# A change to a kernel

A Trainium2 kernel in raw Bass. Each change is traced through the code before it is run; then its result is given, and at the end why.

## The inputs

From the reference program:

~~~python
D_MODEL = 1024
BATCH = 1
SEQ = 256
DEPTH = 1
SC_WIDTH = D_MODEL // 4
SC_GROUPS = 4
SC_KERNEL = 3
SB_HEAD_DIM = 64
SB_HEADS = (D_MODEL // 4) // SB_HEAD_DIM
SB_WIDTH = SB_HEADS * SB_HEAD_DIM
SB_BLOCK = 128
SSM_INNER = D_MODEL // 2
SSM_HEAD_DIM = 64
SSM_HEADS = SSM_INNER // SSM_HEAD_DIM
SSM_GROUPS = 2
SSM_STATE = 64
SSM_CONV = 4
SSM_CHUNK = 256
SSM_CONV_DIM = SSM_INNER + 2 * SSM_GROUPS * SSM_STATE
N_BRANCH = 3
FFN_HIDDEN = -(-8 * D_MODEL // (3 * 256)) * 256
NORM_EPS = 1e-6
N_MOD = 6
PROJ_SIZES = (SC_WIDTH, SC_WIDTH, SC_WIDTH,
              SB_WIDTH, SB_WIDTH, SB_WIDTH,
              SSM_INNER, SSM_CONV_DIM, SSM_HEADS,
              D_MODEL, D_MODEL, D_MODEL)
IN_PROJ = sum(PROJ_SIZES)
MIX_WIDTH = D_MODEL
ATTN_WIDTH = MIX_WIDTH // 2
POOL_WIDTH = MIX_WIDTH - ATTN_WIDTH
N_HEADS = 8
HEAD_DIM = ATTN_WIDTH // N_HEADS
DILATED_BRANCHES = ((128, 1), (512, 4), (2048, 16))
MAX_SPAN = 2048
Q_BLOCK = 128
POOL_WINDOWS = (2, 4, 8, 16)
def setup_inputs(seed=0):
    out = dict(first_inputs(seed))
    for name, value in second_inputs(seed + 1).items():
        if name != "x":
            out[name + "_2"] = value
    return out
def setup_inputs(seed=0):
    import zlib
    import numpy as np
    out = dict(_drawn_inputs(seed))
    spreads = {}
    factors = {'ssm_conv_b': 8.0,
     'ssm_d': 6.394,
     'ssm_norm_w': 4.662,
     'b_ada_2': 5.412,
     'norm1_g_2': 5.341,
     'pool_scale_2': 3.599,
     'norm2_g_2': 3.697}
    for name, (base, spread) in spreads.items():
        noise = np.random.default_rng([zlib.crc32(name.encode()), seed]).standard_normal(out[name].shape)
        drawn = base * np.exp(spread * noise) if base else spread * noise
        out[name] = __import__('jax').numpy.asarray(drawn.astype(out[name].dtype))
    for name, factor in factors.items():
        out[name] = (out[name] * factor).astype(out[name].dtype)
    return out
~~~

## The kernel

This version passes the check below. Parts that the changes do not touch are left out, as marked.

~~~python
from contextlib import ExitStack
import numpy as np
import concourse.bass as bass
from concourse import mybir
ALU = mybir.AluOpType
ACT = mybir.ActivationFunctionType
F32 = mybir.dt.float32
F32R = mybir.dt.float32r
U32 = mybir.dt.uint32
X = mybir.AxisListType.X
P = 128
D = 1024
T = 256
NT = T // P
KC = D // P
# ... lines 16 to 19 left out
HEADS = 8
TOPK = 16
# ... lines 22 to 28 left out
EPS = 1e-6
# ... lines 30 to 47 left out
def DONE(kind, j):
    return AT[kind, j] + 1
# ... lines 50 to 57 left out
    else:
        ROW_OF.append(_n if _n < EARLY_ROWS else ROW_OF[row_before(_n)])
    USE_OF.append(ROW_OF[:_n].count(ROW_OF[_n]) + 1)
# ... lines 61 to 66 stand in the diff
                  ("g_post_ffn", 8), ("norm1", 8), ("norm2", 8), ("ssm_b", 6), ("ssm_w", 24), ("sc_w", 6),
                  ("ssm_norm", 4), ("pool_scale", 4), ("ssm_d", 4), ("dt_b", 8), ("a_log", 8), ("w_dt", 64),
                  ("ident", P), ("tri", P), ("ones", P), ("suffix", P),
                  ("pool_w", 512), ("keys", 256), ("sb_keep", 384), ("sb_bias", 384), ("ssm_bias", 384),
                  ("dist", 384), ("count", 384),
                  ("iota", TOPK)):
# ... lines 73 to 75 left out
def build(nc, stream, mod_w, small, x, band, final_g, experts, out):
    with ExitStack() as ctx:
# ... lines 78 to 81 left out
        def sem(name):
            return ctx.enter_context(nc.semaphore(name))
# ... lines 84 to 86 left out
        def cut(t, at, *dims):
            n = int(np.prod(dims))
            v = t[:, at:at + n]
            if len(dims) == 2:
                return v.rearrange("p (a b) -> p a b", a=dims[0])
            if len(dims) == 3:
                return v.rearrange("p (a b c) -> p a b c", a=dims[0], b=dims[1])
            return v
# ... lines 95 to 101 left out
        x_sb = sb("x_sb", NT * D)[:, :].rearrange("p (t d) -> p t d", t=NT)
        xn = sb("xn", NT * D)[:, :].rearrange("p (t d) -> p t d", t=NT)
        hT_flat = sb("hT", KC * T)
        hT = hT_flat[:, :].rearrange("p (k t) -> p k t", k=KC)
        mT_flat = sb("mT", KC * T)
        mT = mT_flat[:, :].rearrange("p (k t) -> p k t", k=KC)
        diag = sb("diag", D)
        gate_row = sb("gate_row", D)
        spare = sb("spare", UNIT)
        scale_row = [areaB[:, 8192:8704], areaB[:, 8704:9216]]
        shift_row = [areaB[:, 9216:9728], areaA[:, 0:512]]
        modT = sb("modT", 96)
        cols = sb("cols", 64)
        stat = sb("stat", 64)
        dtb = sb("dtb", 192)
        ps = ctx.enter_context(nc.psum_tensor("ps", [P, 8, 512], F32))
        BM, BX = 2, 7
        B3 = 3
        def c_(name, a=0, b=None):
            lo, hi = SMALL[name]
            return sm[:, lo + a:(hi if b is None else lo + b)]
# ... lines 123 to 170 left out
        score = [cut(areaA, 4096 + 512 * h, 512) for h in range(HEADS)]
# ... lines 172 to 176 left out
        qh = cut(areaA, 3072, 2, 512)
        spread_w = [cut(mod_sum, n * FEW * P, FEW, P) for n in range(2)]
        final_row = diag[:, :]
# ... lines 180 to 192 left out
        c_in, small_in, late_in, x_in, band_in, final_in = (sem("c_in"), sem("small_in"), sem("late_in"), sem("x_in"),
                                                            sem("band_in"), sem("final_in"))
        w_in = [sem(f"w_in{s}") for s in range(RING)]
        unit_done = sem("unit_done")
        dve_step, act_step = sem("dve_step"), sem("act_step")
        c_silu = sem("c_silu")
        sq_sum, mean_sq, root = sem("sq_sum"), sem("mean_sq"), sem("root")
        xn_ready, x_T, col_ready, hT_act, hT_dve = (sem("xn_ready"), sem("x_T"), sem("col_ready"), sem("hT_act"),
                                                    sem("hT_dve"))
        evac = sem("evac")
        diag_ready, row_mm, row_ready = sem("diag_ready"), sem("row_mm"), sem("row_ready")
# ... lines 204 to 215 left out
        res_done = sem("res_done")
# ... lines 217 to 220 left out
        at_s, at_max, at_exp, at_p, at_T, at_pT, at_pv, at_o = (
            sem("at_s"), sem("at_max"), sem("at_exp"), sem("at_p"), sem("at_T"), sem("at_pT"), sem("at_pv"),
            sem("at_o"))
# ... lines 224 to 229 stand in the diff
            sem("rows_open"), sem("row_used"), sem("dot_done"), sem("gelu_done"),
            sem("spread_ready"), sem("weigh_step"), sem("y_done"), sem("pool_go"))
        out_ready, out_done = sem("out_ready"), sem("out_done")
# ... lines 233 to 238 left out
        class Steps:
# ... lines 240 to 244 left out
            def wait(self, back=0):
                self.eng.wait_ge(self.s, self.n - back)
        block = ctx.enter_context(nc.Block())
        @block.sync
        def _(sp):
            n_c, n_late = SMALL["c2"][1], SMALL["pool_w"][0]
            sp.dma_start(sm[:, 0:n_c], small[:, 0:n_c]).then_inc(c_in, 16)
            for m in range(MOD_EARLY):
                sp.dma_start(mod_place(m), mod_w[m]).then_inc(mod_arrived(m)[0], 16)
                if m == 1:
                    sp.dma_start(x_sb, x).then_inc(x_in, 16)
# ... lines 256 to 260 left out
            def load(i, s, split):
# ... lines 262 to 264 left out
                else:
                    sp.wait_ge(unit_done, RING * i + (s - RING + 1))
# ... lines 267 to 282 left out
            sp.dma_start(out[0:P, :], xn[:, 0, :]).then_inc(out_done, 16)
            for b in range(2):
                sp.wait_ge(out_ready, 2 + b)
                sp.dma_start(out[P:2 * P, 512 * b:512 * b + 512], xn[:, 1, 512 * b:512 * b + 512]).then_inc(out_done, 16)
            sp.wait_ge(out_done, 48)
        @block.tensor
        def _(pe):
            mm = nc.tensor.matmul
            def arrived(kind, j):
                u = AT[kind, j]
                pe.wait_ge(w_in[u % RING], 16 * (u // RING + 1))
                return slot[u % RING]
            def mod_sum_over_partitions(m, columns=None):
                for b in range(2):
                    o = columns[b] if columns else ps[:, BM, 2 * m + b:2 * m + b + 1]
                    at = T * sum_place(m) + b * P
# ... lines 299 to 307 left out
            def gemm_T(w, bank, rhs, new=None):
                for b in range(2):
                    for k in range(KC):
                        if new is not None and b == 0:
                            hT_chunk(new, k)
                        at = (b * KC + k) * P
                        last = mm(ps[:, bank, b * T:(b + 1) * T], w[:, at:at + P], rhs[:, k, :],
                                  start=(k == 0), stop=(k == KC - 1))
                return last
# ... lines 317 to 326 left out
            def gemm3_T(w, bank, new=None):
                for b in range(2):
                    for k in range(KC):
                        if new is not None and b == 0:
                            hT_chunk(new, k)
                        at = (b * KC + k) * P
# ... lines 333 to 336 left out
            def bank_free():
                n = evacs[0]
                evacs[0] += 1
                if n >= 2:
                    pe.wait_ge(evac, n - 1)
                return n % 2
            def proj_T(kind, j):
                w = arrived(kind, j)
                gemm_T(w, bank_free(), hT, 0 if (kind, j) == ("xbc", 0) else None).then_inc(unit_done, 1)
            def transposes(n):
                for t in range(NT):
                    pe.wait_ge(xn_ready, NT * n + t + 1)
                    for k in range(KC):
                        last = nc.tensor.transpose(ps[:, B3 + k // 2, (k % 2) * T + t * P:(k % 2) * T + (t + 1) * P],
                                                   xn[:, t, k * P:(k + 1) * P], c_("ident"))
                        if t == NT - 1 and k % 2:
                            last.then_inc(x_T, 1)
            def hT_chunk(n, k):
                m = 2 * (k // 4) + k % 2 + 1
                if k // 2 % 2:
                    pe.wait_ge(hT_dve, 4 * n + m)
                elif n in (1, 2):
# ... lines 359 to 371 stand in the diff
                for t in range(NT):
                    for k in range(4):
                        kk = 4 * (j % 2) + k
                        last = mm(ps[:, bank + t, :], lhs[:, kk, t * P:(t + 1) * P], w[:, 512 * k:512 * k + 512],
                                  start=(kk == (4 if late_first else 0)), stop=(kk == (3 if late_first else KC - 1)),
                                  skip_group_check=late_first)
                last.then_inc(unit_done, 1)
# ... lines 379 to 384 left out
            for t in range(NT):
                for k in range(KC):
# ... lines 387 to 399 left out
            last.then_inc(unit_done, 1)
# ... lines 401 to 407 left out
            pe.wait_ge(evac, 8)
# ... lines 409 to 415 left out
            for j in range(12):
# ... lines 417 to 437 left out
                if j == 5:
# ... lines 439 to 443 left out
                    mm(acs[:, 8:16], c_("tri"), dtb[:, 24:32], start=False, stop=True).then_inc(acs_col_mm, 1)
                if j == 6:
                    pe.wait_ge(acs_read, 1)
                    pe.wait_ge(sb_att, 1)
                    pe.wait_ge(evac, 9)
                    for h in range(4):
# ... lines 450 to 452 left out
                        last = mm(o[:, P:T], v1[:, 1, 64 * h:64 * h + 64], sba[:, h, T:T + P], start=False, stop=True,
                                  skip_group_check=True)
# ... lines 455 to 457 left out
                    for h in range(8):
                        o = ps[:, B3 + h // 2, (h % 2) * T:(h % 2) * T + T]
                        mm(o, a_rep[:, h, :], sm[:, lo:lo + T], start=True, stop=True)
                        last = mm(o[:, P:T], a_rep[:, 8 + h, :], c_("tri"), start=False, stop=True,
                                  skip_group_check=True)
# ... lines 463 to 471 left out
                if j == 8:
                    pe.wait_ge(w_ready, 16)
                    for h in range(8):
# ... lines 475 to 478 left out
                        last = mm(o[:, P:T], x_tok[:, 1, 64 * h:64 * h + 64], decay[:, h, T:T + P], start=False, stop=True,
                                  skip_group_check=True)
# ... lines 481 to 495 left out
            for j in range(4):
# ... lines 497 to 502 left out
                at = 0
# ... lines 504 to 518 left out
            def down(w, first, final):
                for f in range(2):
                    for t in range(NT):
                        for n in range(2):
                            cols_f = slice(f * D + 512 * n, f * D + 512 * n + 512)
                            last = mm3(ps[:, B3 + 2 * n + t, :],
                                       [v[:, f, t * P:(t + 1) * P] for v in (hid_h, hid_l)],
                                       [v[:, cols_f] for v in w], first and f == 0, final and f == 1,
                                       skip_group_check=True)
# ... lines 528 to 556 left out
            pe.wait_ge(res_done, 2)
# ... lines 558 to 560 left out
            for j in range(4):
                w = parts("qk2", j)
                if j >= 2:
                    pe.wait_ge(evac, 23 + j - 1)
                gemm3_T(w, j % 2, 2 if j == 0 else None).then_inc(unit_done, 1)
            def token_major(kind, bank):
                for j in range(2):
# ... lines 568 to 573 left out
                    last.then_inc(unit_done, 1)
            token_major("v2", B3)
            def att_scores(b):
                pe.wait_ge(evac, 29)
# ... lines 578 to 587 left out
            def att_transposes(b):
                pe.wait_ge(at_p, b + 1)
                if b == 0:
                    pe.wait_ge(evac, 31)
# ... lines 592 to 594 left out
                for n in range(4):
                    for m in range(3):
                        at = 384 * n + P * m
                        last = nc.tensor.transpose(flat[:, at:at + P], pnrm[:, n, P * m:P * m + P], c_("ident"))
                last.then_inc(at_T, 1)
            def att_values(b):
# ... lines 601 to 603 left out
                else:
                    pe.wait_ge(row_ready, 6)
                for n in range(4):
# ... lines 607 to 610 left out
                    last = mm(o[:, P:T], v2[:, 1, 64 * h:64 * h + 64], pT[:, n, T:384], start=False, stop=True,
                              skip_group_check=True)
                last.then_inc(at_pv, 1)
            att_scores(0)
            pe.wait_ge(res_done, 4)
# ... lines 616 to 621 left out
            for g in range(4):
                o = ps[:, g // 2, (g % 2) * T:(g % 2) * T + T]
                mm(o, u2[:, 0, g * P:(g + 1) * P], band_sb[:, 0, g, :], start=True, stop=True)
                last = mm(o[:, P:T], u2[:, 1, g * P:(g + 1) * P], band_sb[:, 1, g, P:T], start=False, stop=True,
                          skip_group_check=True)
            last.then_inc(pool_mm, 1)
            pe.wait_ge(pool_ev, 1)
            for g in range(4):
                last = mm(ps[:, g // 2, (g % 2) * T:(g % 2) * T + T], c_("pool_w", g * P, (g + 1) * P),
# ... lines 631 to 635 left out
            wide("wo2", 1, mT, True)
            pe.wait_ge(at_o, 1)
            broadcast_row(3)
            wide("wo2", 3, mT, True)
# ... lines 640 to 649 stand in the diff
                    pe.wait_ge(row_ready, 12)
                if h >= 2:
                    pe.wait_ge(s_ready, h - 1)
                for t in range(NT):
                    for p in range(2):
                        last = mm(ps[:, (BM, BX)[h % 2], (2 * t + p) * P:(2 * t + p + 1) * P],
                                  qh[:, h % 2, p * T + t * P:p * T + (t + 1) * P], c_("keys", p * P, (p + 1) * P),
                                  start=True, stop=True)
                last.then_inc(s_mm, 1)
            def head_scores(h):
# ... lines 660 to 669 stand in the diff
                t = g % GROUPS // (GROUPS // NT)
                for n in range(FEW * g, FEW * g + FEW):
                    pe.wait_ge(spread_ready, n + 1)
                    first, final = n in (0, TOPK), n >= EXPERTS_EACH - 2 * TOPK and n % TOPK == TOPK - 1
                    for b in range(2):
                        last = mm(ps[:, B3 + 2 * t + b, :], spread_w[n // FEW % 2][:, n % FEW, :],
                                  row[ROW_OF[n]][:, D + 512 * b:D + 512 * b + 512], start=first, stop=final)
                        if n == EXPERTS_EACH - 1:
# ... lines 678 to 684 stand in the diff
                expert_sum(2 * h - 7)
                head_scores(h)
            expert_sum(8)
            sub_scores(HEADS - 1)
# ... lines 689 to 691 left out
        def _(act):
            step = Steps(act, act_step)
            A = nc.scalar.activation
            def squares(n, source, outs):
                for m, (s, o) in enumerate(zip(source, outs)):
                    A(o, s, ACT.Square, accum_out=stat[:, 8 * (n % 4) + m:8 * (n % 4) + m + 1]).then_inc(sq_sum, 1)
            def residual_squares(n, m):
                for t in range(NT):
                    act.wait_ge(res_done, NT * (n - 1) + t + 1)
                    A(xn[:, t, :], x_sb[:, t, :], ACT.Square, accum_out=stat[:, 8 * (m % 4) + t:8 * (m % 4) + t + 1])\
                        .then_inc(sq_sum, 1)
            def square_root(n, w):
                act.wait_ge(mean_sq, n + 1)
                A(stat[:, 32 + 2 * (n % 8):32 + 2 * (n % 8) + w], stat[:, 48 + 2 * (n % 8):48 + 2 * (n % 8) + w],
                  ACT.Sqrt).then_inc(root, 1)
            def hT_part(n):
                for k in (0, 1, 4, 5):
                    act.wait_ge(x_T, KC // 2 * n + k // 2 + 1)
                    src = ps[:, B3 + k // 2, (k % 2) * T:(k % 2) * T + T]
                    act.wait_ge(col_ready, (1, 3, 4, 8)[n])
                    scale, bias = (cols[:, c + k:c + k + 1] for c in (16 * n, 16 * n + 8))
# ... lines 713 to 718 stand in the diff
                A(dst, src, func, scale=scale).then_inc(evac, 1)
            def split_hi(u, i=0):
                act.wait_ge(w_in[u % RING], i * 16 + 16 * (u // RING + 1))
# ... lines 722 to 731 stand in the diff
            act.wait_ge(x_in, 16)
            squares(0, [x_sb[:, t, :] for t in range(NT)], [xn[:, t, :] for t in range(NT)])
            square_root(0, 2)
            act.wait_ge(small_in, 16)
            A(dtb[:, 32:40], c_("a_log"), ACT.Exp).then_inc(a_exp, 1)
            hT_part(0)
# ... lines 738 to 745 left out
            A(dtb[:, 64:80], dtb[:, 48:64], ACT.Exp, scale=-1.0).then_inc(dt_exp, 1)
            act.wait_ge(dt_one, 1)
            A(dtb[:, 96:112], dtb[:, 80:96], ACT.Ln).then_inc(dt_log, 1)
# ... lines 749 to 756 left out
            step.wait()
            step(A(sbl, sbl, ACT.Exp, scale=-1.0))
            step.wait()
            A(sbl, sbl, ACT.Ln, bias=1.0).then_inc(sb_log, 1)
            for b in range(6):
                act.wait_ge(conv_done, b + 1)
                A(xbc[:, b, :], xbc[:, b, :], ACT.Silu, bias=c_("ssm_b", b, b + 1)).then_inc(xbc_ready, 1)
# ... lines 764 to 766 left out
            for j in range(12):
                copy_out("gl", j, gates[:, 2 * j:2 * j + 2, :], func=ACT.Sigmoid, bank=n % 2)
                n += 1
                if j == 4:
                    act.wait_ge(sb_arg, 1)
                    A(sba, sba, ACT.Exp).then_inc(sb_att, 1)
                    for t in range(NT):
                        act.wait_ge(xs_T, t + 1)
                        A(x_tok[:, t, :], ps[:, BX, :], ACT.Identity).then_inc(x_tok_ready, 1)
                if j == 6:
                    act.wait_ge(sb_out, 1)
                    A(yb, ps[:, BX, :].rearrange("p (b t) -> p b t", b=2), ACT.Identity).then_inc(sb_y, 1)
# ... lines 779 to 783 left out
                if j == 9:
                    act.wait_ge(yms, 1)
                    A(ysq[:, 0:2, :], ysq[:, 0:2, :], ACT.Sqrt).then_inc(yroot, 1)
# ... lines 787 to 790 left out
            act.wait_ge(unit_done, DONE("wo", 3))
# ... lines 792 to 798 left out
            for f in range(2):
                act.wait_ge(unit_done, DONE("gu", f))
                A(sg[:, f, :], ps[:, f, 0:T], ACT.Silu).then_inc(silu_done, 1)
                split_hi(SPLIT0 + 3 + f)
            with act.Fori(1, PAIRS) as i:
                for f in range(2):
                    act.wait_ge(unit_done, 3 * i + (AT["gu", 2 + f] - 3 + 1))
                    act.wait_ge(hid_ready, 2 * i + (f - 1))
                    A(sg[:, f, :], ps[:, f, 0:T], ACT.Silu).then_inc(silu_done, 1)
# ... lines 808 to 812 left out
            act.wait_ge(unit_done, DONE("dn", PAIRS - 1))
# ... lines 814 to 825 left out
            def token_major(kind, dst, bank):
                act.wait_ge(unit_done, DONE(kind, 1))
                for t in range(NT):
                    A(dst[:, t, :], ps[:, bank + t, :], ACT.Identity).then_inc(evac, 1)
            token_major("v2", v2, B3)
            def att_exp(b):
                act.wait_ge(at_max, b + 1)
                for n in range(4):
                    for t, (lo, hi) in enumerate(((0, P), (P, 384))):
                        A(pnrm[:, n, lo:hi], pexp[:, n, lo:hi], ACT.Exp, scale=0.125,
                          bias=stat[:, 4 * t + n:4 * t + n + 1]).then_inc(at_exp, 1)
            def pT_copy(b):
# ... lines 838 to 840 left out
                A(pT, flat_ps[:, 0:1536].rearrange("p (a b) -> p a b", a=4), ACT.Identity).then_inc(at_pT, 1)
# ... lines 842 to 846 left out
            row_copy(2, gate_halves)
# ... lines 848 to 853 left out
            A(pooled, flat_ps[:, 0:1024].rearrange("p (a b) -> p a b", a=4), ACT.Identity).then_inc(pool_ev, 1)
            act.wait_ge(pool_out, 1)
            for g in range(4):
                A(mT[:, 4 + g, :], flat_ps[:, g * T:(g + 1) * T], ACT.Identity,
                  scale=c_("pool_scale", g, g + 1)).then_inc(act_step if g < 3 else pool_y, 1)
            step.n += 3
# ... lines 860 to 869 stand in the diff
            def head_copy(h):
                act.wait_ge(unit_done, DONE("wq", h))
# ... lines 872 to 880 stand in the diff
                act.wait_ge(top_v, n + 1)
                v = gate_h[0][:, n, :] if n < 2 else gate_h[(n - 1) % 2]
                A(v, v, ACT.Exp).then_inc(top_exp, 1)
            def gelu(g):
                size = 2 if g < HEADS * GROUPS - 1 else 1
# ... lines 886 to 892 stand in the diff
            head_copy(3)
            gate_exp(1)
            for g in range(HEADS * GROUPS):
                gelu(g)
                if g in (2, 4, 6, 8):
                    head_copy(4 + (g - 2) // 2)
                if g == 9:
                    score_copy(HEADS - 1)
                if g % GROUPS == 5 and g // GROUPS < HEADS - 1:
                    gate_exp(g // GROUPS + 2)
# ... lines 903 to 915 stand in the diff
            def load_mods(m0, m1):
                with pool.Fori(m0 // 2, m1 // 2) as i:
# ... lines 918 to 958 left out
            for u in range(AT["dn", PAIRS - 1], AT["qk2", 2]):
                split_lo(u)
# ... lines 961 to 972 stand in the diff
                    pool.wait_ge(row_used, row_before(n) + 1)
                pool.indirect_dma_start(row[ROW_OF[n]], None, experts,
# ... lines 975 to 977 left out
        def _(dve):
            V = nc.vector
            step = Steps(dve, dve_step)
            def rstd(n, pieces):
                need = {0: 2, 1: 6, 2: 8, 3: 12, 4: 14, 5: 16, 6: 18}[n]
                dve.wait_ge(sq_sum, need)
                src = stat[:, 8 * (n % 4):8 * (n % 4) + 2]
                if pieces == 2:
                    step(V.tensor_tensor(stat[:, 8 * (n % 4) + 4:8 * (n % 4) + 6], src,
                                         stat[:, 8 * (n % 4) + 2:8 * (n % 4) + 4], ALU.add))
                    step.wait()
                    src = stat[:, 8 * (n % 4) + 4:8 * (n % 4) + 6]
                V.tensor_scalar(stat[:, 48 + 2 * (n % 8):50 + 2 * (n % 8)], src, 1.0 / D, EPS, ALU.mult, ALU.add)\
                    .then_inc(mean_sq, 1)
                dve.wait_ge(root, n + 1)
                r = stat[:, 32 + 2 * (n % 8):34 + 2 * (n % 8)]
                step(V.reciprocal(r, r))
                step.wait()
                return r
            def normalise(n, r):
                for t in range(NT):
                    V.tensor_scalar(xn[:, t, :], x_sb[:, t, :], r[:, t:t + 1], None, ALU.mult).then_inc(xn_ready, 1)
            def hT_part(n):
                dve.wait_ge(col_ready, (1, 3, 4, 8)[n])
                for k in (2, 3, 6, 7):
                    dve.wait_ge(x_T, KC // 2 * n + k // 2 + 1)
                    src = ps[:, B3 + k // 2, (k % 2) * T:(k % 2) * T + T]
                    scale, bias = (cols[:, c + k:c + k + 1] for c in (16 * n, 16 * n + 8))
                    ins = V.tensor_scalar(hT[:, k, :], src, scale, bias, ALU.mult, ALU.add)
                    if n in (1, 2):
                        step(ins)
                        step(V.tensor_scalar(hT_h[:, k, :], src, scale, bias, ALU.mult, ALU.add))
                        step.wait()
                        ins = V.tensor_tensor(hT_l[:, k, :], hT[:, k, :], hT_h[:, k, :].bitcast(F32), ALU.subtract)
                    ins.then_inc(hT_dve, 1)
            def mod_products(places, first, vec, wait_for):
                o = [mod_sum[:, n * T:(n + 1) * T] for n in (first, first + 1)]
                for k in range(KC):
                    for n in range(2):
# ... lines 1017 to 1019 left out
                        else:
                            wait_for(1 if k < KC - 1 or n == 0 else 0)
# ... lines 1022 to 1032 left out
            def mod_units(m0, m1):
                for m in range(m0, m1, 2):
# ... lines 1035 to 1041 left out
                    for ins in mod_products([mod_place(m), mod_place(m + 1)], sum_place(m), vec, step.wait):
                        step(ins)
            def modulation(m0, m1):
                dve.wait_ge(mod_used, m1)
                V.tensor_tensor(modT[:, 2 * m0:2 * m1], ps[:, BM, 2 * m0:2 * m1], c_("mod_b", 2 * m0, 2 * m1),
                                ALU.add).then_inc(mod_read, 1)
# ... lines 1048 to 1050 left out
            def spread(n, vec):
                if n:
                    dve.wait_ge(row_mm, 2 * n)
                V.tensor_tensor(diag3, ident8, vec.unsqueeze(2).to_broadcast([P, 8, P]), ALU.mult)\
                    .then_inc(diag_ready, 1)
            def residual(n, r, rows):
                dve.wait_ge(row_ready, rows)
                for t in range(NT):
                    for b in (t, NT + t):
                        lo = 512 * (b // 2)
                        src = ps[:, B3 + b, :]
                        if r is None:
                            step(V.tensor_tensor(xn[:, t, lo:lo + 512], src, gate_row[:, lo:lo + 512], ALU.mult))
                        else:
                            step(V.scalar_tensor_tensor(out=xn[:, t, lo:lo + 512], in0=src, scalar=r[:, t:t + 1],
                                                        in1=gate_row[:, lo:lo + 512], op0=ALU.mult, op1=ALU.mult))
                    step.wait()
                    V.tensor_tensor(x_sb[:, t, :], x_sb[:, t, :], xn[:, t, :], ALU.add).then_inc(res_done, 1)
# ... lines 1069 to 1244 left out
            with dve.Fori(1, PAIRS) as i:
                split_lo(SPLIT0 + 5 - 3, i)
                dve.wait_ge(unit_done, 3 * i + (AT["dn", 0] - 3 + 1))
# ... lines 1248 to 1263 left out
            step.wait()
            V.tensor_copy(cols[:, 40:48], modT[:, 48:56]).then_inc(col_ready, 1)
            spread(1, modT[:, 40:48])
            residual(1, rstd(3, 2), 4)
            dve.wait_ge(res_done, 4)
# ... lines 1269 to 1273 left out
            V.scalar_tensor_tensor(out=modT[:, 80:88], in0=modT[:, 80:88], scalar=1.0, in1=c_("norm2"),
                                   op0=ALU.add, op1=ALU.mult).then_inc(col_ready, 2)
            dve.wait_ge(col_ready, 6)
            V.tensor_copy(cols[:, 48:56], modT[:, 80:88]).then_inc(col_ready, 1)
            V.tensor_copy(cols[:, 56:64], modT[:, 72:80]).then_inc(col_ready, 1)
            for b in range(2):
# ... lines 1280 to 1289 left out
                step.wait()
# ... lines 1291 to 1294 left out
                step.wait()
                V.tensor_scalar(mx, stat[:, 8:16], -0.125, None, ALU.mult).then_inc(at_max, 1)
# ... lines 1297 to 1300 left out
                step.wait()
                for t, (lo, hi) in enumerate(((0, P), (P, 384))):
                    step(V.tensor_reduce(stat[:, 16 + 4 * t:20 + 4 * t], pnrm[:, :, lo:hi], X, ALU.add))
                step.wait()
                step(V.reciprocal(stat[:, 16:24], stat[:, 16:24]))
                step.wait()
                for t, (lo, hi) in enumerate(((0, P), (P, 384))):
                    ins = V.tensor_tensor(pnrm[:, :, lo:hi], pnrm[:, :, lo:hi],
                                          stat[:, 16 + 4 * t:20 + 4 * t].unsqueeze(2).to_broadcast([P, 4, hi - lo]),
                                          ALU.mult)
                    if t == 0:
                        step(ins)
                step.wait()
                ins.then_inc(at_p, 1)
# ... lines 1315 to 1326 stand in the diff
                n_step[0] += 1
            def settled():
                dve.wait_ge(route_step, n_step[0])
            def top16(values, spare, out_v, out_i):
# ... lines 1331 to 1341 left out
                settled()
                for q in lists:
# ... lines 1344 to 1350 stand in the diff
                top16([sc4[:, q, :] for q in lists], [rest[:, q, :] for q in lists],
                      [sv[:, q, :] for q in lists], [si[:, q, :] for q in lists])
                own(V.tensor_copy(sif[:, 2 * t:2 * t + 2, :], si[:, 2 * t:2 * t + 2, :]))
                own(V.tensor_tensor(cand[:, t, :].rearrange("p (i j) -> p i j", i=TOPK),
                                    sv[:, 2 * t, :].unsqueeze(2).to_broadcast([P, TOPK, TOPK]),
                                    sv[:, 2 * t + 1, :].unsqueeze(1).to_broadcast([P, TOPK, TOPK]), ALU.add))
                settled()
            def route_pairs(h, t):
                part = slice(TOPK * t, TOPK * (t + 1))
                top16([cand[:, t, :]], [cand_rest[:, t, :]], [tv[:, t, :]], [ti[:, part]])
                halves = ((ALU.logical_shift_right, 4), (ALU.bitwise_and, 15))
                for p, (op, by) in enumerate(halves):
# ... lines 1363 to 1379 left out
                at = NT * TOPK * h + TOPK * t
                V.scalar_tensor_tensor(out=idx[:, at:at + TOPK], in0=pick[0][:, part], scalar=float(P),
                                       in1=pick[1][:, part], op0=ALU.mult, op1=ALU.add).then_inc(idx_ready, 1)
# ... lines 1383 to 1388 left out
            def normalise_gates(n):
                z = stat[:, 0:1 if n < 2 else NT]
                dve.wait_ge(top_exp, n + 1)
                V.tensor_reduce(z, gate_of(n), X, ALU.add).then_inc(weigh_step, 1)
                dve.wait_ge(weigh_step, n * 3 + 1)
                V.reciprocal(z, z).then_inc(weigh_step, 1)
# ... lines 1395 to 1398 left out
            def dot_product(n):
                t = n // TOPK % NT
                u = row[ROW_OF[n]][:, 0:D]
                dve.wait_ge(row_in[ROW_OF[n]], 16 * USE_OF[n])
                V.tensor_tensor_reduce(u, u, xn[:, t, :], 1.0, 0.0, ALU.mult, ALU.add,
                                       now[n // FEW % 4][:, n % FEW:n % FEW + 1]).then_inc(dot_done, 1)
            def spread_weight(n):
                t, h, r = n // TOPK % NT, n // (NT * TOPK), n % FEW
# ... lines 1407 to 1409 left out
                V.tensor_scalar(spread_w[n // FEW % 2][:, r, :], c_("ident"), act_now[n // FEW % 4][:, r:r + 1],
                                gate_h[h % 2][:, t, n % TOPK:n % TOPK + 1], ALU.mult, ALU.mult)\
# ... lines 1412 to 1418 stand in the diff
                        step(V.tensor_tensor(half, half, rows[b], op))
                    step.wait()
            def last_residual(t, b):
                half = slice(512 * b, 512 * b + 512)
                step(V.tensor_tensor(y_tmp[:, half], ps[:, B3 + 2 * t + b, :], gate_row[:, half], ALU.mult))
                step.wait()
                ins = V.tensor_tensor(x_sb[:, t, half], x_sb[:, t, half], y_tmp[:, half], ALU.add)
                if t == 1 or b == 1:
                    ins.then_inc(res_done, 1)
# ... lines 1428 to 1430 left out
            route_keys(0, 0)
            route_pairs(0, 0)
# ... lines 1433 to 1438 stand in the diff
            less_maximum(1)
            dot_product(2)
# ... lines 1441 to 1445 left out
            for g in range(1, HEADS * GROUPS - 1):
# ... lines 1447 to 1462 left out
                elif k == 5:
                    dve.wait_ge(row_ready, 12)
                    dve.wait_ge(row_used, EXPERTS_EACH - TOPK)
                    last_residual(0, 0)
                    last_residual(0, 1)
                elif k == 6:
                    dve.wait_ge(sq_sum, 17)
                    V.tensor_scalar(stat[:, 60:61], stat[:, 16:17], 1.0 / D, EPS, ALU.mult, ALU.add)\
                        .then_inc(mean_sq, 1)
            last = EXPERTS_EACH - FEW
            dot_product(last)
            for n in range(last + 1, EXPERTS_EACH):
                dot_product(n)
# ... lines 1476 to 1482 stand in the diff
                                   op0=ALU.mult, op1=ALU.mult).then_inc(out_ready, 1)
            for b in range(2):
                dve.wait_ge(y_done, b + 1)
                last_residual(1, b)
            dve.wait_ge(sq_sum, 19)
# ... lines 1488 to 1494 stand in the diff
                half = slice(512 * b, 512 * b + 512)
                V.scalar_tensor_tensor(out=xn[:, 1, half], in0=x_sb[:, 1, half], scalar=stat[:, 45:46],
                                       in1=final_row[:, half], op0=ALU.mult, op1=ALU.mult).then_inc(out_ready, 1)
def _cols(v):
    return np.asarray(v).reshape(-1, P).T
def _t_units(w):
    w = w.reshape(KC, P, -1, 2, P).transpose(2, 1, 3, 0, 4)
# ... lines 1502 to 1505 left out
def _pair_blocks(w):
    k = w.shape[0] // P
    return w.reshape(k, P, KC // 2, 2, P).transpose(2, 1, 3, 0, 4).reshape(KC // 2, P, -1)
def _mod_units(w):
    return w.reshape(KC, P, -1, T).transpose(2, 1, 0, 3).reshape(-1, P, UNIT)
def _constants():
    p, c = np.arange(P)[:, None], np.arange(P)[None, :]
    key, wide = np.arange(P)[:, None], np.arange(T)[None, :]
# ... lines 1514 to 1531 left out
def kernel(**inputs):
# ... lines 1533 to 1542 left out
    at = np.cumsum([0, 768, 256, 256, 256, 512, 768, 8, 3072])
# ... lines 1544 to 1592 left out
~~~

## The check

Each version is built for the chip and then run in the instruction-level simulator with its race detector on. The run must end, and the outputs must be finite and agree with the reference within bounds. A version can fail by a data race, a semaphore race, a deadlock, NaN or inf, wrong values, a read of memory that it has not written, or a refusal by the build. The simulator fills memory that was never written with NaN and refuses most reads of bytes that still belong to an earlier tile.

## Change 1, to the kernel above

~~~diff
--- before.py
+++ after.py
@@ -61,6 +61,7 @@
 def gelus_through(n):
     last = EXPERTS_EACH - FEW
     return n // 2 + 1 if n < last else last // 2 + n - last + 1
+HT_LAST = 12
 SMALL = {}
 _at = 0
 for _name, _n in (("c", 8), ("c2", 8), ("mod_b", 96), ("g_pre_mix", 8), ("g_pre_ffn", 8), ("g_post_mix", 8),
@@ -224,6 +225,8 @@
         at_read = sem("at_read")
         pool_mm, pool_ev, pool_out, pool_y = sem("pool_mm"), sem("pool_ev"), sem("pool_out"), sem("pool_y")
         s_mm, s_ready = sem("s_mm"), sem("s_ready")
+        wo2_first, q_first_mm, q_first, s_first_mm, s_first = (sem("wo2_first"), sem("q_first_mm"), sem("q_first"),
+                                                               sem("s_first_mm"), sem("s_first"))
         top_v, top_exp, idx_ready = sem("top_v"), sem("top_exp"), sem("idx_ready")
         row_in = [sem(f"row_in{r}") for r in range(ROWS)]
         rows_open, row_used, dot_done, gelu_done, spread_ready, weigh_step, y_done, pool_go = (
@@ -359,13 +362,15 @@
                     pe.wait_ge(hT_lo, 4 * (n - 1) + m)
                 else:
                     pe.wait_ge(hT_act, 4 * n + m)
+            def broadcast_half(n, h):
+                pe.wait_ge(diag_ready, n + 1)
+                if 2 * n + h > 0:
+                    pe.wait_ge(row_ready, 2 * n + h)
+                mm(ps[:, BX, :], c_("ones"), diag[:, 512 * h:512 * h + 512], start=True, stop=True)\
+                    .then_inc(row_mm, 1)
             def broadcast_row(n):
                 for h in range(2):
-                    pe.wait_ge(diag_ready, n + 1)
-                    if 2 * n + h > 0:
-                        pe.wait_ge(row_ready, 2 * n + h)
-                    mm(ps[:, BX, :], c_("ones"), diag[:, 512 * h:512 * h + 512], start=True, stop=True)\
-                        .then_inc(row_mm, 1)
+                    broadcast_half(n, h)
             def wide(kind, j, lhs, late_first=False):
                 w = arrived(kind, j)
                 bank = B3 + 2 * (j // 2)
@@ -640,10 +645,50 @@
             pe.wait_ge(row_ready, 8)
             att_values(1)
             pe.wait_ge(at_o, 2)
-            wide("wo2", 0, mT, True)
-            broadcast_row(4)
-            wide("wo2", 2, mT, True)
-            transposes(3)
+            wo2_rest = [arrived("wo2", 0), arrived("wo2", 2)]
+            def wo2_tile(t, n):
+                for k in range(4):
+                    last = mm(ps[:, B3 + 2 * n + t, :], mT[:, k, t * P:(t + 1) * P],
+                              wo2_rest[n][:, 512 * k:512 * k + 512], start=False, stop=(k == 3), skip_group_check=True)
+                return last
+            wo2_tile(0, 0)
+            wo2_tile(0, 1).then_inc(wo2_first, 1)
+            wo2_tile(1, 0).then_inc(unit_done, 1)
+            wo2_tile(1, 1).then_inc(unit_done, 1)
+            def transposes_of(t):
+                pe.wait_ge(xn_ready, NT * 3 + t + 1)
+                for k in range(KC):
+                    last = nc.tensor.transpose(ps[:, B3 + t + 2 * (k // 4), (k % 4) * P:(k % 4 + 1) * P],
+                                               xn[:, t, k * P:(k + 1) * P], c_("ident"))
+                    if k % 4 == 3:
+                        last.then_inc(x_T, 2)
+            def first_query(t):
+                w = arrived("wq", 0)
+                for b in range(2):
+                    for k in range(KC):
+                        if b == 0:
+                            pe.wait_ge(hT_act, HT_LAST + KC * t + k + 1)
+                        at = (b * KC + k) * P
+                        last = mm(ps[:, 0, b * T + t * P:b * T + (t + 1) * P], w[:, at:at + P],
+                                  hT[:, k, t * P:(t + 1) * P], start=(k == 0), stop=(k == KC - 1))
+                return last
+            def first_scores(t):
+                for p in range(2):
+                    last = mm(ps[:, BM, (2 * t + p) * P:(2 * t + p + 1) * P],
+                              qh[:, 0, p * T + t * P:p * T + (t + 1) * P], c_("keys", p * P, (p + 1) * P),
+                              start=True, stop=True)
+                return last
+            transposes_of(0)
+            first_query(0).then_inc(q_first_mm, 1)
+            pe.wait_ge(q_first, 1)
+            first_scores(0).then_inc(s_first_mm, 1)
+            broadcast_half(4, 0)
+            transposes_of(1)
+            broadcast_half(4, 1)
+            first_query(1).then_inc(unit_done, 1)
+            pe.wait_ge(evac, 32)
+            pe.wait_ge(s_first, 1)
+            first_scores(1).then_inc(s_mm, 1)
             def sub_scores(h):
                 pe.wait_ge(evac, 31 + h + 1)
                 if h == 1:
@@ -660,10 +705,9 @@
                 w = arrived("wq", h)
                 if h >= 2:
                     pe.wait_ge(evac, 31 + h - 1)
-                gemm_T(w, h % 2, hT, 3 if h == 0 else None).then_inc(unit_done, 1)
-                if h == 0:
-                    sub_scores(0)
-                    broadcast_row(5)
+                gemm_T(w, h % 2, hT).then_inc(unit_done, 1)
+                if h in (1, 2):
+                    broadcast_half(5, h - 1)
                 if h >= 2:
                     sub_scores(h - 1)
             def expert_sum(g):
@@ -678,7 +722,7 @@
                             last.then_inc(y_done, 1)
                     if n < EXPERTS_EACH - 1:
                         last.then_inc(row_used, 1)
-            for h in range(4):
+            for h in range(1, 4):
                 head_scores(h)
             for h in range(4, HEADS):
                 expert_sum(2 * h - 8)
@@ -713,6 +757,12 @@
                     A(hT[:, k, :], src, ACT.Identity, scale=scale, bias=bias).then_inc(hT_act, 1)
                     if n in (1, 2):
                         A(hT_h[:, k, :], src, ACT.Identity, scale=scale, bias=bias).then_inc(hTh_act, 1)
+            def hT_tile(t):
+                act.wait_ge(col_ready, 8)
+                for k in range(KC):
+                    act.wait_ge(x_T, KC // 2 * (3 + t) + 2 * (k // 4) + 2)
+                    A(hT[:, k, t * P:(t + 1) * P], ps[:, B3 + t + 2 * (k // 4), (k % 4) * P:(k % 4 + 1) * P],
+                      ACT.Identity, scale=cols[:, 48 + k:49 + k], bias=cols[:, 56 + k:57 + k]).then_inc(hT_act, 1)
             def copy_out(kind, j, dst, func=ACT.Identity, scale=1.0, bank=0, w=512):
                 act.wait_ge(unit_done, DONE(kind, j))
                 src = ps[:, bank, :].rearrange("p (b t) -> p b t", b=2)
@@ -722,10 +772,12 @@
                 if u >= SPLIT0 + RING:
                     act.wait_ge(unit_done, i * RING + (u - RING + 1))
                 A(w_hi[u % RING], slot[u % RING], ACT.Identity).then_inc(hi_ready, 1)
+            def half_copy(n, h, half):
+                act.wait_ge(row_mm, 2 * n + h + 1)
+                A(half, ps[:, BX, :], ACT.Identity).then_inc(row_ready, 1)
             def row_copy(n, halves):
                 for h in range(2):
-                    act.wait_ge(row_mm, 2 * n + h + 1)
-                    A(halves[h], ps[:, BX, :], ACT.Identity).then_inc(row_ready, 1)
+                    half_copy(n, h, halves[h])
             gate_halves = [gate_row[:, 0:512], gate_row[:, 512:1024]]
             act.wait_ge(c_in, 16)
             A(cols[:, 48:64], c_("c", 0, 16), ACT.Silu).then_inc(c_silu, 1)
@@ -860,10 +912,26 @@
             pT_copy(1)
             row_copy(3, scale_row)
             o_copy(1)
-            row_copy(4, shift_row)
-            residual_squares(3, 5)
-            square_root(5, 2)
-            hT_part(3)
+            A(stat[:, 46:47], c_("ones", 0, 1), ACT.Sqrt)
+            for t in range(NT):
+                act.wait_ge(res_done, 5 + t)
+                A(xn[:, t, :], x_sb[:, t, :], ACT.Square, accum_out=stat[:, 8 + t:9 + t]).then_inc(sq_sum, 1)
+                act.wait_ge(mean_sq, 6 + t)
+                A(stat[:, 42 + t:43 + t], stat[:, 58 + t:59 + t], ACT.Sqrt).then_inc(root, 1)
+                if t == 0:
+                    hT_tile(0)
+                    act.wait_ge(q_first_mm, 1)
+                    A(cut(qh[:, 0, :], 0, 2, T)[:, :, 0:P], cut(ps[:, 0, :], 0, 2, T)[:, :, 0:P], ACT.Identity)\
+                        .then_inc(q_first, 1)
+                    act.wait_ge(s_first_mm, 1)
+                    A(score[0][:, 0:T], ps[:, BM, 0:T], ACT.Identity).then_inc(s_first, 1)
+                    half_copy(4, 0, shift_row[0])
+            hT_tile(1)
+            half_copy(4, 1, shift_row[1])
+            act.wait_ge(unit_done, DONE("wq", 0))
+            A(cut(qh[:, 0, :], 0, 2, T)[:, :, P:T], cut(ps[:, 0, :], 0, 2, T)[:, :, P:T], ACT.Identity).then_inc(evac, 1)
+            act.wait_ge(s_mm, 1)
+            A(score[0][:, T:2 * T], ps[:, BM, T:2 * T], ACT.Identity).then_inc(s_ready, 1)
             def score_copy(h):
                 act.wait_ge(s_mm, h + 1)
                 A(score[h], ps[:, (BM, BX)[h % 2], :], ACT.Identity).then_inc(s_ready, 1)
@@ -872,9 +940,8 @@
                 if h >= 2:
                     act.wait_ge(s_mm, h - 1)
                 A(qh[:, h % 2, :], ps[:, h % 2, :], ACT.Identity).then_inc(evac, 1)
-                if h == 0:
-                    score_copy(0)
-                    row_copy(5, gate_halves)
+                if h in (1, 2):
+                    half_copy(5, h - 1, gate_halves[h - 1])
                 if h >= 2:
                     score_copy(h - 1)
             def gate_exp(n):
@@ -886,7 +953,6 @@
                 for r in range(0, FEW, size):
                     act.wait_ge(dot_done, FEW * g + r + size)
                     A(act_now[g % 4][:, r:r + size], now[g % 4][:, r:r + size], ACT.Gelu).then_inc(gelu_done, 1)
-            head_copy(0)
             head_copy(1)
             gate_exp(0)
             head_copy(2)
@@ -903,13 +969,13 @@
                 if g == HEADS * GROUPS - 2:
                     act.wait_ge(res_done, NT * 3 + 1)
                     A(xn[:, 0, :], x_sb[:, 0, :], ACT.Square, accum_out=stat[:, 16:17]).then_inc(sq_sum, 1)
-            act.wait_ge(mean_sq, 7)
+            act.wait_ge(mean_sq, 8)
             A(stat[:, 44:45], stat[:, 60:61], ACT.Sqrt).then_inc(root, 1)
             for b in range(2):
                 act.wait_ge(res_done, NT * 3 + 2 + b)
                 A(xn[:, 1, 512 * b:512 * b + 512], x_sb[:, 1, 512 * b:512 * b + 512], ACT.Square,
                   accum_out=stat[:, 18 + b:19 + b]).then_inc(sq_sum, 1)
-            act.wait_ge(mean_sq, 8)
+            act.wait_ge(mean_sq, 9)
             A(stat[:, 45:46], stat[:, 61:62], ACT.Sqrt).then_inc(root, 1)
         @block.gpsimd
         def _(pool):
@@ -961,12 +1027,13 @@
             hT_split(2)
             for u in range(AT["qk2", 2], SPLIT0 + SPLITS):
                 split_lo(u)
-            pool.wait_ge(row_mm, 12)
-            pool.dma_start(final_row[:, :], final_g).then_inc(final_in, 16)
             pool.wait_ge(rows_open, 1)
             for n in range(EXPERTS_EACH):
                 if n % TOPK == 0:
                     pool.wait_ge(idx_ready, n // TOPK + 1)
+                if n == NT * TOPK:
+                    pool.wait_ge(row_mm, 12)
+                    pool.dma_start(final_row[:, :], final_g).then_inc(final_in, 16)
                 if n == LATE_AT:
                     pool.wait_ge(unit_done, DONE("wq", HEADS - 1))
                 if row_before(n) >= 0:
@@ -1315,12 +1382,25 @@
             dve.wait_ge(col_ready, 6)
             spread(3, modT[:, 80:88])
             spread(4, modT[:, 72:80])
-            dve.wait_ge(unit_done, DONE("wo2", 2))
-            residual(2, None, 6)
-            dve.wait_ge(res_done, 6)
-            spread(5, modT[:, 88:96])
-            normalise(3, rstd(5, 1))
-            hT_part(3)
+            dve.wait_ge(row_ready, 6)
+            for t in range(NT):
+                if t == 0:
+                    dve.wait_ge(wo2_first, 1)
+                else:
+                    dve.wait_ge(unit_done, DONE("wo2", 2))
+                for n in range(2):
+                    step(V.tensor_tensor(xn[:, t, 512 * n:512 * n + 512], ps[:, B3 + 2 * n + t, :],
+                                         gate_row[:, 512 * n:512 * n + 512], ALU.mult))
+                step.wait()
+                V.tensor_tensor(x_sb[:, t, :], x_sb[:, t, :], xn[:, t, :], ALU.add).then_inc(res_done, 1)
+                dve.wait_ge(sq_sum, 15 + t)
+                V.tensor_scalar(stat[:, 58 + t:59 + t], stat[:, 8 + t:9 + t], 1.0 / D, EPS, ALU.mult, ALU.add)\
+                    .then_inc(mean_sq, 1)
+                dve.wait_ge(root, 6 + t)
+                r = stat[:, 42 + t:43 + t]
+                step(V.reciprocal(r, r))
+                step.wait()
+                V.tensor_scalar(xn[:, t, :], x_sb[:, t, :], r, None, ALU.mult).then_inc(xn_ready, 1)
             n_step = [0]
             def own(ins):
                 ins.then_inc(route_step, 1)
@@ -1344,7 +1424,9 @@
                     own(V.max_index(out_i[q][:, 8:16], out_v[q][:, 8:16], spare[q]))
                 settled()
             def route_keys(h, t):
-                if t == 0:
+                if h == 0 and t == 0:
+                    dve.wait_ge(s_first, 1)
+                else:
                     dve.wait_ge(s_ready, h + 1)
                 sc4 = score[h].rearrange("p (q n) -> p q n", q=4)
                 lists = range(2 * t, 2 * t + 2)
@@ -1412,7 +1494,7 @@
                     .then_inc(spread_ready, 1)
             def scale_shift(t):
                 dve.wait_ge(row_ready, 10)
-                dve.wait_ge(x_T, 4 * KC // 2)
+                dve.wait_ge(x_T, KC // 2 * (4 + t))
                 for rows, op in ((scale_row, ALU.mult), (shift_row, ALU.add)):
                     for b in range(2):
                         half = xn[:, t, 512 * b:512 * b + 512]
@@ -1433,6 +1515,7 @@
             less_maximum(0)
             scale_shift(0)
             route_keys(0, 1)
+            spread(5, modT[:, 88:96])
             dot_product(0)
             dot_product(1)
             route_pairs(0, 1)
@@ -1476,7 +1559,7 @@
                 spread_weight(n - 1)
             spread_weight(EXPERTS_EACH - 1)
             dve.wait_ge(final_in, 16)
-            dve.wait_ge(root, 7)
+            dve.wait_ge(root, 8)
             step(V.reciprocal(stat[:, 44:45], stat[:, 44:45]))
             step.wait()
             V.scalar_tensor_tensor(out=xn[:, 0, :], in0=x_sb[:, 0, :], scalar=stat[:, 44:45], in1=final_row,
@@ -1488,7 +1571,7 @@
             step(V.tensor_tensor(stat[:, 17:18], stat[:, 18:19], stat[:, 19:20], ALU.add))
             step.wait()
             V.tensor_scalar(stat[:, 61:62], stat[:, 17:18], 1.0 / D, EPS, ALU.mult, ALU.add).then_inc(mean_sq, 1)
-            dve.wait_ge(root, 8)
+            dve.wait_ge(root, 9)
             step(V.reciprocal(stat[:, 45:46], stat[:, 45:46]))
             step.wait()
             for b in range(2):
~~~

### Trace

1. Hunks in order.
- `HT_LAST = 12` and five new semaphores.
- PE: `broadcast_row` is split into halves. The last two wo2 units become `wo2_tile` (banks 3 to 6). New `transposes_of`, `first_query` (bank 0) and `first_scores` (bank BM=2) follow. `head_scores` loses h=0, and row 5 moves into h=1 and h=2.
- ACT: `hT_tile`, `half_copy`, a per-tile square/root sequence with a stray Sqrt to `stat[:, 46:47]`, and split copies of `qh` and `score[0]`. Final `mean_sq` waits become 8 and 9.
- Pool: the `final_row` DMA moves to n == 32.
- DVE: per-tile residual and normalise, `route_keys` wait, `scale_shift` count, `spread(5)` moved, root waits 8 and 9.

2. wo2. `wide(...,True)` for j=1,3 opened banks 3+t and 5+t with kk 4..7. `wo2_tile(t, n)` writes `B3 + 2 * n + t` from `mT[:, k]`, k 0..3, `start=False, stop=(k == 3)`: the same sums. Does the first `unit_done` free a slot too soon? It sits on `wo2_tile(1, 0)`, the last reader of wo2 0. The second sits on the last reader of wo2 2. The Trainium skill's TensorE page says matmuls complete in program order, so both are sound, and the total stays two.

3. DVE against PE on PSUM. `wo2_first` means banks 3 and 5 are finished. DVE reads those while PE writes 4 and 6. For t=1 DVE waits for `DONE("wo2", 2)` and reads 4 and 6. PE meanwhile may run `transposes_of(0)` into 3 and 5, after `xn_ready` 7, which follows DVE's reads of them. `transposes_of(1)` writes 4 and 6 after `xn_ready` 8. No bank has two engines at once.

4. Counts of the norm.
- `rstd` for n=0..4 leaves `mean_sq`=5, `root`=5, `sq_sum`=14, `res_done`=4.
- t=0: `res_done` 5, `sq_sum` 15, `mean_sq` 6, `root` 6.
- t=1: 6, 16, 7, 7.
- The final stages reach `mean_sq` 8 and 9 and `root` 8 and 9, as edited; `sq_sum` waits of 17 and 19 still fit.

Columns 8+t, 58+t and 42+t are those of old n=5. `stat` 46 belongs to n=7, which the printed code never uses. The `ones` it reads lies before `pool_w`, inside the part that `small_in` covers.

5. `xn` hand-overs. DVE's add reads `xn[:, t, :]` and increments `res_done`. ACT then squares into the same bytes and increments `sq_sum`. DVE waits for `sq_sum` 15+t before writing `xn` again. The reciprocal is followed by `step.wait()` before `r` is used as a scalar, which matters because the Trainium skill's VectorE page says a `[P,1]` scalar read straight after its producer is stale. This closes.

6. `x_T`. Three `transposes` calls give 12. `transposes_of(0)` makes 14, then 16; t=1 makes 18, 20. `hT_tile` waits `4*(3+t) + 2*(k//4) + 2`: 14 for k 0..3, 16 for k 4..7, then 18 and 20. At 14, bank 3 is complete and ACT reads it while PE writes bank 5. `scale_shift` waits 16 and 20, so the in-place change of `xn[:, t]` follows its transposes.

7. `hT_act`. Three `hT_part` calls of four give 12. `first_query(t)` waits 12+8t+k+1: 13..20, then 21..28. ACT increments exactly eight per tile. Overwriting `hT` is safe against older matmuls since `x_T` 14 follows them in PE order. `first_query(0)` reads columns 0:128 and ACT's tile 1 writes 128:256, which are disjoint.

8. Bank 0 and `qh`. `first_query(0)` writes columns b*256..b*256+127. ACT copies them after `q_first_mm`. PE returns to bank 0 only after `q_first` 1, then broadcasts and transposes elsewhere. `first_query(1)` writes the other columns, and its completion is `unit_done` for wq 0. ACT copies those and makes evac 32. PE waits evac 32 before `first_scores(1)`. Start flags clear only bits of finished groups, not their data. The view `cut(qh[:, 0, :], 0, 2, T)` is [P,2,256] on both sides.

9. Bank BM and `score[0]`. `first_scores(0)` fills 0:256, and ACT copies it before `s_first`. PE waits for `s_first` before writing 256:512, so no BM conflict. `sc4` lists 0,1 for t=0 are exactly the first 256 columns. `route_keys(0, 0)` waits for `s_first` and `route_keys(0, 1)` for `s_ready` 1. `score[0]` lies in `areaA` at 4096; its previous attention tenants are not fully printed, but PE's `at_o` 2 and the `xn_ready` 7 chain precede the write.

10. Bank BX and row 4. Half 0 needs `diag_ready` 5 and `row_ready` 8, both earlier. `at_o` 2 precedes it. Half 1 needs `row_ready` 9, made by `half_copy(4, 0)`, which ACT issues before it turns to tile 1's squares. PE reaches half 1 after `transposes_of(1)`, whose `xn_ready` 8 needs ACT's tile 1 root, which comes after `half_copy(4, 0)`. ACT needs row_mm 9 there, and PE issues it before those transposes. No cycle.

11. Row 5. `spread(5)` waits `row_mm` 10 after `route_keys(0, 1)`. PE at h=1 waits `diag_ready` 6 and `row_ready` 10. DVE on the way needs `row_ready` 10 and `s_ready` 1, both made before PE's h=1. ACT's `head_copy(1)` gives 11. PE's h=2 issues half 1 before `sub_scores(1)`, whose `row_ready` 12 comes from `head_copy(2)`. That needs wq 2's `unit_done`, already given. `gate_exp(0)` between them needs only `top_v` 1 from DVE. `gate_row` is rewritten only after DVE's tile 1 residual, since `diag_ready` 6 follows it.

12. Could the Pool stall, or write `diag` too early? At n=32 it waits `idx_ready` 3, then `row_mm` 12, so both broadcasts from `diag` are over. PE's h=1 and h=2 need nothing from row gathers beyond what DVE has before `dot_product(0)`, as `spread(5)` precedes it. Head 1's scores reach DVE through `head_copy(2)`, without the Pool.

13. Gathers now start before `row_mm` 12. Could a row buffer overlap live data? `row` and the `rows_open` increment are left out. `idx_ready` 1 still follows DVE's tile 1 residual, hence all wo2 matmuls and their `mT` reads. Still live then are, among others, `hT`, `xn`, `qh`, the score buffers and wq slots, which also lived on past the old start point; `diag` has its own tensor.

14. Routing now also runs beside `hT_tile(1)` and `half_copy(4, 1)` into `areaA[:, 0:512]`. The old order ran routing of (0,0) between that row's write and its read by `scale_shift`, so a scratch overlap would already have spoiled it.

15. Weighing. Counts, bank ownership and wait cycles all close. The riskiest access is the early gather, closed by `idx_ready` behind `dve.wait_ge(unit_done, DONE("wo2", 2))`; next is the second half of bank BM, closed by `pe.wait_ge(s_first, 1)`. The residue of doubt is the unseen aliasing of row buffers. The forecast is a pass.

Verdict before the run: it passes the check (chance of passing: 84 in 100).

### Result

The version passed the check. It also gave the right result on a Trainium2 chip.

## Why change 1 passed

A near version failed with a data race:

~~~text
PsumBankConflict: PSUM bank conflict (core 0): Activation READ(ps) and the earlier PE WRITE(ps) both use PSUM bank 3, partitions 0-31, and nothing orders them: the earlier instruction is PE instruction #2431 and engine Activation is only synchronized with PE instructions through #2429.
Prior Instruction I-1910 :  PE Matmult out=[dt.float32@ps_set+1920:[[4096, 128], [1, 128]]] in=[dt.float32@small_set+288:[[3504, 128], [1, 128]], dt.float32@xn_set+384:[[2048, 128], [1, 128]]] start_tensor_calc=True stop_tensor_calc=True is_transpose=True tile_size=(128, 128) tile_position=(0, 0)  update:S[x_T]++1
[cut]
~~~

From that version to this one:

~~~diff
--- before.py
+++ after.py
@@ -661,6 +661,6 @@
                     last = nc.tensor.transpose(ps[:, B3 + t + 2 * (k // 4), (k % 4) * P:(k % 4 + 1) * P],
                                                xn[:, t, k * P:(k + 1) * P], c_("ident"))
-                    if k % 2:
-                        last.then_inc(x_T, 1)
+                    if k % 4 == 3:
+                        last.then_inc(x_T, 2)
             def first_query(t):
                 w = arrived("wq", 0)
@@ -761,5 +761,5 @@
                 act.wait_ge(col_ready, 8)
                 for k in range(KC):
-                    act.wait_ge(x_T, KC // 2 * (3 + t) + k // 2 + 1)
+                    act.wait_ge(x_T, KC // 2 * (3 + t) + 2 * (k // 4) + 2)
                     A(hT[:, k, t * P:(t + 1) * P], ps[:, B3 + t + 2 * (k // 4), (k % 4) * P:(k % 4 + 1) * P],
                       ACT.Identity, scale=cols[:, 48 + k:49 + k], bias=cols[:, 56 + k:57 + k]).then_inc(hT_act, 1)
~~~

The change could most easily have broken in the new per-tile transposes, which put four 128-column blocks into one bank: `ps[:, B3 + t + 2 * (k // 4), (k % 4) * P:(k % 4 + 1) * P]`. For t=0, k 0..3 fill bank 3 and k 4..7 fill bank 5. ACT must not read bank 3 until all four blocks are written.

Two lines hold this together. PE increments only at the end of a bank, `if k % 4 == 3:` with `last.then_inc(x_T, 2)`, so `x_T` goes from 12 to 14 and 16. ACT waits for `2 * (k // 4) + 2` above 12, which is 14 for k 0..3 and 16 for k 4..7.

The near version incremented after every odd k and waited for `k // 2 + 1`. At k=0 ACT waited for 13, met after two blocks, while PE could still be writing the other two into bank 3. The message names that pair: an ACT read and a PE transpose in bank 3 that updates `x_T`, its output at offset 1920. PE instruction #2431 is the write, with ACT synchronised only through #2429, two instructions earlier, which fits one pair of blocks.

The rule is in the message and on the Trainium skill's PSUM page: two engines on the same bank and quadrant must be ordered, even at disjoint columns.

The trace in hindsight. Step 6 decided it: it recounted `x_T` as 14, 16, 18, 20 and saw that at 14 bank 3 is complete while PE writes bank 5. That is exactly what the near version lacked. Step 15 ranked the early gather and bank BM as riskiest, while the run of the near version points to the `x_T` granularity; the trace had closed that place all the same. Steps 4, 7, 8 and 9 recount correctly from the printed lines. Steps 9, 13 and 14 rested partly on left-out lines: the earlier tenants of `areaA`, the row buffers, and the routing scratch. The pass settles those doubts for this build in the simulator, and the run on a chip gave the right result.

To carry over. When transposes are regrouped so that four blocks share a PSUM bank, check that the semaphore the reading engine waits on reaches its value only after the last write to that whole bank, not after the columns being read, unless PE waits for that read before it writes the rest of the bank.
